# MoE routing: rank matmuls folded onto a per-partition prefix of the assignment mask, and Vector-engine bookkeeping moved off the critical path

A Trainium2 kernel in raw Bass, reviewed for correctness before it was run.

## The reference

~~~python
import math
import jax, jax.numpy as jnp
from jax import lax
import numpy as np
D_MODEL = 1024
BATCH = 1
SEQ = 128
DEPTH = 2
DEC_BATCH = 1
DEC_SEQ = 512
PAST_LEN = 128
GRID_W = 64
H_A = 4
DQK_A = 64
DV_A = 128
QK_W_A = H_A * 2 * DQK_A
W_A = H_A * DV_A
G_B = 4
DG_B = 64
W_B = G_B * DG_B
CHUNK_B = 128
H_C = 4
DK_C = 64
DV_C = 64
WK_C = H_C * DK_C
W_C = H_C * DV_C
CHUNK_C = 64
MIX_W = W_A + W_B + W_C
OFF_QA = 0
OFF_KA = OFF_QA + QK_W_A
OFF_VA = OFF_KA + QK_W_A
OFF_UB = OFF_VA + W_A
OFF_VB = OFF_UB + W_B
OFF_IC = OFF_VB + W_B
OFF_FC = OFF_IC + W_C
OFF_QC = OFF_FC + 2 * WK_C
OFF_GC = OFF_QC + 2 * WK_C
N_IN = OFF_GC + W_C
Q_BLOCK = 128
ROPE_THETA = 10000.0
N_EXP = 16
N_GROUP = 4
EXP_PER_GROUP = N_EXP // N_GROUP
TOP_K = 2
GROUP_TOP = 2
D_FF_E = 512
MOE_BLOCK = 128
LN_EPS = 1e-5
ALPHA = (2 * DEPTH) ** 0.25
BETA = (8 * DEPTH) ** -0.25
kernel_name = 'hybrid_diffusion_step'
def layer_norm(x, g, b):
    xf = x.astype(jnp.float32)
    mu = xf.mean(-1, keepdims=True)
    var = jnp.square(xf - mu).mean(-1, keepdims=True)
    y = (xf - mu) * lax.rsqrt(var + LN_EPS)
    return (y * g.astype(jnp.float32) + b.astype(jnp.float32)).astype(x.dtype)
def rms_norm(x, g):
    xf = x.astype(jnp.float32)
    y = xf * lax.rsqrt(jnp.mean(xf * xf, -1, keepdims=True) + LN_EPS)
    return (y * g.astype(jnp.float32)).astype(x.dtype)
def ada_modulation(cond, w, b):
    m = jax.nn.silu(cond) @ w + b
    return m.reshape(cond.shape[0], 6, D_MODEL)
def modulate(x, shift, scale):
    return x * (1 + scale[:, None, :]) + shift[:, None, :]
def axial_rope(x):
    L = x.shape[1]
    rows_n = L // GRID_W
    row = jnp.repeat(jnp.arange(rows_n), GRID_W).astype(jnp.float32)
    col = jnp.tile(jnp.arange(GRID_W), rows_n).astype(jnp.float32)
    half = DQK_A // 2
    quarter = half // 2
    inv = ROPE_THETA ** (-jnp.arange(quarter, dtype=jnp.float32) / quarter)
    def rot(xp, pos):
        ang = pos[:, None] * inv
        cos = jnp.cos(ang)[None, :, None, None, :]
        sin = jnp.sin(ang)[None, :, None, None, :]
        x1, x2 = xp[..., :quarter], xp[..., quarter:]
        return jnp.concatenate([x1 * cos - x2 * sin, x2 * cos + x1 * sin], -1)
    out = jnp.concatenate([rot(x[..., :half], row), rot(x[..., half:], col)], -1)
    return out.astype(x.dtype)
def attn_split(proj):
    B, L = proj.shape[:2]
    q = proj[..., OFF_QA:OFF_QA + QK_W_A].reshape(B, L, H_A, 2, DQK_A)
    k = proj[..., OFF_KA:OFF_KA + QK_W_A].reshape(B, L, H_A, 2, DQK_A)
    v = proj[..., OFF_VA:OFF_VA + W_A].reshape(B, L, H_A, DV_A)
    return q, k, v
def diff_attention(q, k, v, lam):
    B, Lq = q.shape[:2]
    nb = Lq // Q_BLOCK
    qb = q.reshape(B, nb, Q_BLOCK, H_A, 2, DQK_A).swapaxes(0, 1)
    scale = DQK_A ** -0.5
    def one(qblk):
        s = jnp.einsum('bqhmd,bkhmd->bhmqk', qblk, k).astype(jnp.float32) * scale
        p = jax.nn.softmax(s, axis=-1)
        pd = p[:, :, 0] - lam * p[:, :, 1]
        return jnp.einsum('bhqk,bkhe->bqhe', pd.astype(v.dtype), v)
    o = lax.map(one, qb)
    return o.swapaxes(0, 1).reshape(B, Lq, H_A, DV_A)
def diff_attn_out(o, g, lam_init):
    B, L = o.shape[:2]
    return (rms_norm(o, g) * (1.0 - lam_init)).reshape(B, L, W_A)
def chunk_mlp(proj, ln_g, ln_b, w_s, b_s):
    B, L = proj.shape[:2]
    u = jax.nn.gelu(proj[..., OFF_UB:OFF_UB + W_B])
    v = layer_norm(jax.nn.gelu(proj[..., OFF_VB:OFF_VB + W_B]), ln_g, ln_b)
    vr = v.reshape(B, L // CHUNK_B, CHUNK_B, G_B, DG_B)
    mixed = jnp.einsum('gij,bnjgd->bnigd', w_s, vr) + b_s.T[None, None, :, :, None]
    return u * mixed.reshape(B, L, W_B)
def hgrn_lower_bounds(lb_logits):
    p = jax.nn.softmax(lb_logits.astype(jnp.float32), axis=1)
    cs = jnp.cumsum(p, axis=1)
    return cs - cs[:, :1]
def hgrn_scan(q, k, logf, i, s0):
    B, L = q.shape[:2]
    n = L // CHUNK_C
    def chunks(t):
        return t.astype(jnp.float32).reshape(B, n, CHUNK_C, *t.shape[2:]).swapaxes(0, 1)
    mask = jnp.tril(jnp.ones((CHUNK_C, CHUNK_C), bool))[None, :, :, None, None]
    def step(S, inp):
        qc, kc, gc, ic = inp
        b = jnp.cumsum(gc, axis=1)
        o_inter = jnp.einsum('bthd,bhde->bthe', qc * jnp.exp(b), S)
        diff = b[:, :, None] - b[:, None, :]
        dec = jnp.exp(jnp.where(mask, diff, -jnp.inf))
        a = jnp.einsum('bthd,bshd,btshd->bhts', qc, kc, dec)
        o_intra = jnp.einsum('bhts,bshe->bthe', a, ic)
        b_last = b[:, -1]
        S_new = jnp.exp(b_last)[..., None] * S + jnp.einsum(
            'bshd,bshe->bhde', kc * jnp.exp(b_last[:, None] - b), ic)
        return S_new, o_inter + o_intra
    s_fin, o = lax.scan(step, s0.astype(jnp.float32), (chunks(q), chunks(k), chunks(logf), chunks(i)))
    return o.swapaxes(0, 1).reshape(B, L, H_C, DV_C), s_fin
def hgrn_mixer(proj, lb, norm_g, s_fwd0, s_bwd0):
    B, L = proj.shape[:2]
    i = proj[..., OFF_IC:OFF_IC + W_C].reshape(B, L, H_C, DV_C)
    gate = proj[..., OFF_GC:OFF_GC + W_C]
    outs = []
    states = []
    for d, s0 in enumerate((s_fwd0, s_bwd0)):
        fpre = proj[..., OFF_FC + d * WK_C:OFF_FC + (d + 1) * WK_C].astype(jnp.float32)
        q = proj[..., OFF_QC + d * WK_C:OFF_QC + (d + 1) * WK_C].reshape(B, L, H_C, DK_C)
        f = lb[d] + (1.0 - lb[d]) * jax.nn.sigmoid(fpre)
        logf = jnp.log(f).reshape(B, L, H_C, DK_C)
        k = (1.0 - f).reshape(B, L, H_C, DK_C)
        ii = i
        if d == 1:
            q, k, logf, ii = jnp.flip(q, 1), jnp.flip(k, 1), jnp.flip(logf, 1), jnp.flip(ii, 1)
        o, s = hgrn_scan(q, k, logf, ii, s0)
        if d == 1:
            o = jnp.flip(o, 1)
        outs.append(o)
        states.append(s)
    o = rms_norm(outs[0] + outs[1], norm_g.reshape(H_C, DV_C)).astype(proj.dtype)
    o = o.reshape(B, L, W_C) * jax.nn.silu(gate)
    return o, jnp.stack(states, axis=1)
def moe_ffn(h, w_router, router_bias, wg, wu, wd):
    B, L, D = h.shape
    T = B * L
    xt = h.reshape(T, D)
    scores = jax.nn.sigmoid((xt @ w_router).astype(jnp.float32))
    sel = scores + router_bias.astype(jnp.float32)
    gscore = lax.top_k(sel.reshape(T, N_GROUP, EXP_PER_GROUP), GROUP_TOP)[0].sum(-1)
    gbest = jnp.argmax(gscore, axis=-1)
    in_grp = (jnp.arange(N_EXP) // EXP_PER_GROUP)[None, :] == gbest[:, None]
    _, eidx = lax.top_k(jnp.where(in_grp, sel, -jnp.inf), TOP_K)
    wsel = jnp.take_along_axis(scores, eidx, axis=-1)
    wsel = wsel / wsel.sum(-1, keepdims=True)
    A = T * TOP_K
    e_flat = eidx.reshape(-1)
    t_flat = jnp.repeat(jnp.arange(T, dtype=jnp.int32), TOP_K)
    w_flat = wsel.reshape(-1)
    order = jnp.argsort(e_flat)
    e_s, t_s, w_s = e_flat[order], t_flat[order], w_flat[order]
    counts = jax.ops.segment_sum(jnp.ones((A,), jnp.int32), e_flat, num_segments=N_EXP)
    starts = jnp.cumsum(counts) - counts
    pcounts = (counts + MOE_BLOCK - 1) // MOE_BLOCK * MOE_BLOCK
    pends = jnp.cumsum(pcounts)
    pstarts = pends - pcounts
    dest = pstarts[e_s] + jnp.arange(A, dtype=jnp.int32) - starts[e_s]
    n_blocks = (A + MOE_BLOCK - 1) // MOE_BLOCK + N_EXP
    n_rows = n_blocks * MOE_BLOCK
    row_tok = jnp.zeros((n_rows,), jnp.int32).at[dest].set(t_s)
    row_w = jnp.zeros((n_rows,), jnp.float32).at[dest].set(w_s)
    block_e = jnp.minimum(
        jnp.searchsorted(pends, jnp.arange(n_blocks, dtype=jnp.int32) * MOE_BLOCK, side='right'),
        N_EXP - 1)
    xb = xt[row_tok].reshape(n_blocks, MOE_BLOCK, D)
    def expert_block(args):
        xblk, e = args
        a = jax.nn.silu(xblk @ wg[e]) * (xblk @ wu[e])
        return a @ wd[e]
    yb = lax.map(expert_block, (xb, block_e)).reshape(n_rows, D)
    y = jax.ops.segment_sum(yb * row_w[:, None].astype(yb.dtype), row_tok, num_segments=T)
    return y.reshape(B, L, D)
def residual_ffn(x, m, mixed, w_out, ln_g, ln_b, w_router, router_bias, wg, wu, wd):
    x = layer_norm(ALPHA * x + m[:, 2][:, None, :] * (mixed @ w_out), ln_g[0], ln_b[0])
    h = modulate(x, m[:, 3], m[:, 4])
    y = moe_ffn(h, w_router, router_bias, wg, wu, wd)
    return layer_norm(ALPHA * x + m[:, 5][:, None, :] * y, ln_g[1], ln_b[1])
def setup_inputs(seed: int = 0) -> dict:
    key = jax.random.key(seed)
    ks = jax.random.split(key, 26)
    f32 = jnp.float32
    nrm = lambda k, s: jax.random.normal(k, s, f32)
    return {
        'x_prompt': nrm(ks[0], (BATCH, SEQ, D_MODEL)),
        'x_sample': nrm(ks[1], (DEC_BATCH, DEC_SEQ, D_MODEL)),
        'c': nrm(ks[2], (DEC_BATCH, D_MODEL)),
        'cache_k': nrm(ks[3], (DEC_BATCH, DEPTH, PAST_LEN, H_A, 2, DQK_A)),
        'cache_v': nrm(ks[4], (DEC_BATCH, DEPTH, PAST_LEN, H_A, DV_A)),
        'state_hgrn': 0.5 * nrm(ks[5], (DEC_BATCH, DEPTH, 2, H_C, DK_C, DV_C)),
        'c_ctx': nrm(ks[6], (D_MODEL,)),
        'w_ada': 0.5 * D_MODEL ** -0.5 * nrm(ks[7], (DEPTH, D_MODEL, 6 * D_MODEL)),
        'b_ada': 0.02 * nrm(ks[8], (DEPTH, 6 * D_MODEL)),
        'w_in': D_MODEL ** -0.5 * nrm(ks[9], (DEPTH, D_MODEL, N_IN)),
        'w_out': BETA * MIX_W ** -0.5 * nrm(ks[10], (DEPTH, MIX_W, D_MODEL)),
        'diff_lambda': 0.1 * nrm(ks[11], (DEPTH, 4, DQK_A)),
        'attn_norm_g': 1.0 + 0.02 * nrm(ks[12], (DEPTH, DV_A)),
        'mlp_ln_g': 1.0 + 0.02 * nrm(ks[13], (DEPTH, W_B)),
        'mlp_ln_b': 0.02 * nrm(ks[14], (DEPTH, W_B)),
        'w_spatial': CHUNK_B ** -0.5 * nrm(ks[15], (DEPTH, G_B, CHUNK_B, CHUNK_B)),
        'b_spatial': 1.0 + 0.02 * nrm(ks[16], (DEPTH, G_B, CHUNK_B)),
        'hgrn_lb': nrm(ks[17], (2, DEPTH, WK_C)),
        'hgrn_norm_g': 1.0 + 0.02 * nrm(ks[18], (DEPTH, W_C)),
        'ln_g': 1.0 + 0.02 * nrm(ks[19], (DEPTH, 2, D_MODEL)),
        'ln_b': 0.02 * nrm(ks[20], (DEPTH, 2, D_MODEL)),
        'w_router': D_MODEL ** -0.5 * nrm(ks[21], (D_MODEL, N_EXP)),
        'router_bias': 0.01 * nrm(ks[22], (N_EXP,)),
        'w_gate': D_MODEL ** -0.5 * nrm(ks[23], (DEPTH, N_EXP, D_MODEL, D_FF_E)),
        'w_up': D_MODEL ** -0.5 * nrm(ks[24], (DEPTH, N_EXP, D_MODEL, D_FF_E)),
        'w_down': BETA * D_FF_E ** -0.5 * nrm(ks[25], (DEPTH, N_EXP, D_FF_E, D_MODEL)),
    }
def reference(x_prompt, x_sample, c, cache_k, cache_v, state_hgrn, c_ctx, w_ada, b_ada, w_in, w_out,
              diff_lambda, attn_norm_g, mlp_ln_g, mlp_ln_b, w_spatial, b_spatial, hgrn_lb, hgrn_norm_g,
              ln_g, ln_b, w_router, router_bias, w_gate, w_up, w_down):
    lb_all = hgrn_lower_bounds(hgrn_lb)
    xp, xs = x_prompt, x_sample
    zero_state = jnp.zeros((xp.shape[0], H_C, DK_C, DV_C), jnp.float32)
    new_k, new_v, new_s = [], [], []
    for l in range(DEPTH):
        lam_init = 0.8 - 0.6 * math.exp(-0.3 * l)
        dl = diff_lambda[l].astype(jnp.float32)
        lam = jnp.exp(jnp.sum(dl[0] * dl[1])) - jnp.exp(jnp.sum(dl[2] * dl[3])) + lam_init
        m_p = ada_modulation(c_ctx[None, :], w_ada[l], b_ada[l])
        h = modulate(xp, m_p[:, 0], m_p[:, 1])
        proj = h @ w_in[l]
        q, k, v = attn_split(proj)
        o_a = diff_attn_out(diff_attention(q, k, v, lam), attn_norm_g[l], lam_init)
        o_b = chunk_mlp(proj, mlp_ln_g[l], mlp_ln_b[l], w_spatial[l], b_spatial[l])
        o_c, s_ctx = hgrn_mixer(proj, lb_all[:, l], hgrn_norm_g[l], zero_state, zero_state)
        mixed = jnp.concatenate([o_a.astype(proj.dtype), o_b, o_c], axis=-1)
        xp = residual_ffn(xp, m_p, mixed, w_out[l], ln_g[l], ln_b[l], w_router, router_bias,
                          w_gate[l], w_up[l], w_down[l])
        new_k.append(k)
        new_v.append(v)
        new_s.append(s_ctx.astype(xp.dtype))
        m_s = ada_modulation(c, w_ada[l], b_ada[l])
        h = modulate(xs, m_s[:, 0], m_s[:, 1])
        proj = h @ w_in[l]
        q, k, v = attn_split(proj)
        q, k = axial_rope(q), axial_rope(k)
        k_all = jnp.concatenate([cache_k[:, l].astype(k.dtype), k], axis=1)
        v_all = jnp.concatenate([cache_v[:, l].astype(v.dtype), v], axis=1)
        o_a = diff_attn_out(diff_attention(q, k_all, v_all, lam), attn_norm_g[l], lam_init)
        o_b = chunk_mlp(proj, mlp_ln_g[l], mlp_ln_b[l], w_spatial[l], b_spatial[l])
        o_c, _ = hgrn_mixer(proj, lb_all[:, l], hgrn_norm_g[l], state_hgrn[:, l, 0], state_hgrn[:, l, 1])
        mixed = jnp.concatenate([o_a.astype(proj.dtype), o_b, o_c], axis=-1)
        xs = residual_ffn(xs, m_s, mixed, w_out[l], ln_g[l], ln_b[l], w_router, router_bias,
                          w_gate[l], w_up[l], w_down[l])
    return (xp, xs, jnp.stack(new_k, axis=1), jnp.stack(new_v, axis=1), jnp.stack(new_s, axis=1))
_drawn_inputs = setup_inputs
def setup_inputs(seed=0):
    import zlib
    import numpy as np
    out = dict(_drawn_inputs(seed))
    spreads = {}
    factors = {'cache_k': 3.676,
     'cache_v': 3.416,
     'state_hgrn': 8.0,
     'diff_lambda': 5.68,
     'attn_norm_g': 30.709,
     'mlp_ln_g': 37.9,
     'mlp_ln_b': 39.354,
     'b_spatial': 37.042,
     'hgrn_norm_g': 40.309}
    for name, (base, spread) in spreads.items():
        noise = np.random.default_rng([zlib.crc32(name.encode()), seed]).standard_normal(out[name].shape)
        drawn = base * np.exp(spread * noise) if base else spread * noise
        out[name] = __import__('jax').numpy.asarray(drawn.astype(out[name].dtype))
    for name, factor in factors.items():
        out[name] = (out[name] * factor).astype(out[name].dtype)
    return out
~~~

## The kernel before

This version passed the check below.

Parts that the change does not touch are left out, as marked.

~~~python
import math
from contextlib import ExitStack
import concourse.bass as bass
from concourse import mybir
from concourse.alu_op_type import AluOpType as ALU
ACT = mybir.ActivationFunctionType
AXX = mybir.AxisListType.X
F32 = mybir.dt.float32
I32 = mybir.dt.int32
U8 = mybir.dt.uint8
P = 128
D = 1024
DEPTH = 2
NT = 5
T = NT * P
KD = D // P
NIN = 3584
HA = 4
DQ = 64
SCALE = DQ ** -0.5
HC = 4
JOBS = [0, 2, 1, 3]
UNITS = [
    [(10, 0, 0), (11, 1, 1), (12, 2, 2), (13, 3, 3), (14, 4, 4), (15, 5, 6), (16, 7, 8)],
    *[[(n, 0, 0), (n + 1, 1, 1), (n + 2, 2, 2), (n + 3, 3, 4), (n + 4, 5, 6), (n + 5, 7, 8)] for n in (17, 23, 29)]]
LEVELS = [64, 32, 16, 8, 4, 2, 1]
NL = len(LEVELS)
GB = 4
NE = 16
DFF = 512
OVB = 9
NB = NE + OVB
NEG = 1e30
ALPHA = (2 * DEPTH) ** 0.25
EPS = 1e-5
W = 512
SLOT = KD * W
COLS = {"F": 2304, "Q": 2816, "I": 2048, "G": 3328, "UV": 1536, "VA": 1024, "KA": 512, "QA": 0}
N_PJ, N_PJA, N_PJV, N_TR, N_VAR, N_ROW = 45, 35, 10, 30, 2 + 3 * NT, 16
# ... lines 40 to 47 left out
def build_program(nc, A):
    with ExitStack() as ctx:
        def sb(name, shape, dt=F32):
            return ctx.enter_context(nc.sbuf_tensor("sb_" + name, shape, dt))
        def sem(name):
            return ctx.enter_context(nc.semaphore(name))
        def dram(name, shape):
            return nc.dram_tensor(name, shape, F32, kind="Internal").ap()
# ... lines 56 to 61 left out
        gate_mod = sb("gate_mod", [P, 2, D])
        cst = sb("cst", [P, C_END])
        masks = sb("masks", [P, 2 * NL + 1, P], U8)
        prm = sb("prm", [P, 1412])
# ... lines 66 to 71 left out
        psum = ctx.enter_context(nc.psum_tensor("psum", [P, 4096], F32))
        ident = cst[:, C_ID:C_ID + P]
        def nat(u):
            return x[:, u % 5, (u // 5) * 512:(u // 5) * 512 + 512]
        ar = arena
        def view(off, n, pattern=None, **kw):
            v = ar[:, off:off + n]
            return v.rearrange(pattern, **kw) if pattern else v
        HG = 5120
# ... lines 81 to 83 left out
        BW = NT * (P + 1)
# ... lines 85 to 92 left out
        AT = view(HG + 12825, 2560, "p (r h t) -> p r h t", r=2, h=2)
        AT2 = view(HG + 12825, 2560)
        S = view(HG + 15385, 1792, "p (r s e) -> p r s e", r=2, s=7)
# ... lines 96 to 140 left out
        def sm(n):
            o[0] += n
            return small[:, o[0] - n:o[0]]
        lbt = sm(DEPTH * 4).rearrange("p (l c) -> p l c", l=DEPTH)
        lbx = sm(DEPTH * 4).rearrange("p (l c) -> p l c", l=DEPTH)
        lbm, lb, omlb, nomlb = sm(4), sm(4), sm(4), sm(4)
        lams, lamn, lamn_l, oml, oml_l = sm(DEPTH * 2), sm(DEPTH), sm(1), sm(DEPTH), sm(1)
        eB = sm(20).rearrange("p (c w) -> p c w", c=4)
        stats = sm(60).rearrange("p (t s f) -> p t s f", t=NT, s=2)
        mv = sm(10).rearrange("p (t f) -> p t f", t=NT)
        rstd = sm(NT)
        ms, rs, msa, rsa = sm(20), sm(20), sm(20), sm(20)
        nmx, negm = sm(2), sm(40)
        Z, rZ, cc = sm(40), sm(40), sm(20)
        score = sm(80).rearrange("p (t e) -> p t e", t=NT)
        gt = sm(20).rearrange("p (t g) -> p t g", t=NT)
        ovc, ovi, ovx = sm(NE), sm(NE), sm(NE)
        wt = sm(10).rearrange("p (t k) -> p t k", t=NT)
        psn = sm(10).rearrange("p (t k) -> p t k", t=NT)
        wsum = sm(NT)
        mhalf = sm(20)
        spare = sm(OVB)
        posi = ismall[:, 0:10].rearrange("p (t k) -> p t k", t=NT)
        rowi, blki = ismall[:, 50:60], sb("blki", [P, 10], I32)[:]
        rowf, blkf = sm(10), sm(10)
        ids = ismall[:, 10:10 + NB]
        novi = ismall[:, 36:37]
        bexi = ismall[:, 40:40 + OVB]
        R = [view(25884 + 80 * i, 80, "p (t e) -> p t e", t=NT) for i in range(12)]
        R9 = view(25884 + 960, OVB * NE, "p (j e) -> p j e", j=OVB)
        R9s = view(25884 + 960 + 144, OVB)
        lamb = view(12288, DEPTH * 4 * 64, "p (l f d) -> p l f d", l=DEPTH, f=4)
        maskf = view(14336, (2 * NL + 1) * P, "p (m t) -> p m t", m=2 * NL + 1)
        lamp = view(13312, DEPTH * 2 * 64, "p (l f d) -> p l f d", l=DEPTH, f=2)
        x_in, consts, lam_in = sem("x_in"), sem("consts"), sem("lam_in")
        bias_in = sem("bias_in")
        cond_ready, ada_mm, ada_free = sem("cond_ready"), sem("ada_mm"), sem("ada_free")
        ada_ready, mod_out = sem("ada_ready"), sem("mod_out")
        zero_out = sem("zero_out")
        pe_setup, lb_exp, setup_done = sem("pe_setup"), sem("lb_exp"), sem("setup_done")
        lbs_ready = sem("lbs_ready")
        landedA = [sem(f"landedA{j}") for j in range(3)]
        landedB = [sem(f"landedB{j}") for j in range(3)]
        landed_m, landed_h = sem("landed_m"), [sem("landed_h0"), sem("landed_h1")]
        row_mm, row_sum, bias2_in, m25_out = sem("row_mm"), sem("row_sum"), sem("bias2_in"), sem("m25_out")
        slots_free = sem("slots_free")
        x_ready, x_spilled, x_back = sem("x_ready"), sem("x_spilled"), sem("x_back")
        m01_in, m2_in, prm_in, ln1_in = sem("m01_in"), sem("m2_in"), sem("prm_in"), sem("ln1_in")
        m34_in, m5_in, ln2_in, kv_in = sem("m34_in"), sem("m5_in"), sem("ln2_in"), sem("kv_in")
        h_ready, tr_done, tr_evac = sem("h_ready"), sem("tr_done"), sem("tr_evac")
        pj_done, pjA, pjV = sem("pj_done"), sem("pjA_evac"), sem("pjV_evac")
        f_ready, g_ready, k_ready = sem("f_ready"), sem("g_ready"), sem("k_ready")
        D_ready, E_ready, Q_ready, K_ready = sem("D_ready"), sem("E_ready"), sem("Q_ready"), sem("K_ready")
        lv_mm, lv_acc, at_zero = sem("lv_mm"), sem("lv_acc"), sem("at_zero")
# ... lines 195 to 204 left out
        h_stored = [sem("h_stored0"), sem("h_stored1")]
        rt_mm, rt_score, m_ready, rank_mm = sem("rt_mm"), sem("rt_score"), sem("m_ready"), sem("rank_mm")
        pos_ready, at_ready, id_mm, ids_ready = sem("pos_ready"), sem("at_ready"), sem("id_mm"), sem("ids_ready")
        xg_in = [sem("xg_in0"), sem("xg_in1")]
        xT_done, xT_act, xT_dve = sem("xT_done"), sem("xT_act"), sem("xT_dve")
# ... lines 210 to 221 left out
        PRE = 2
# ... lines 223 to 314 left out
        def _(pe):
# ... lines 316 to 332 left out
            with pe.Fori(0, DEPTH) as l:
# ... lines 334 to 374 left out
                for ci, c in enumerate(JOBS):
# ... lines 376 to 419 left out
                    if dr == 1:
                        pe.wait_ge(s_ready, nth(l, 4, ci + 1))
                        pe.wait_ge(Q_ready, nth(l, 32, 8 * ci + 8))
                        for h in range(2):
                            r = slice(64 * h, 64 * h + 64)
                            for w in range(NT):
# ... lines 426 to 431 left out
                                pe.matmul(out, qf[r, pair, tk], S[r, 0, ent[0], :], start=False, stop=False)
                                mm = pe.matmul(out, qf[r, 2 + pair, tk], S[r, 1, ent[1], :], start=False, stop=True)
                            mm.then_inc(o_mm, 1)
                pe.wait_ge(o_evac, nth(l, 4, 4))
# ... lines 436 to 447 left out
                for t in range(NT):
                    for g in range(GB):
                        out = psum[:, 1536 + t * 256 + g * 64:1536 + t * 256 + g * 64 + 64]
                        mm = pe.matmul(out, wsT[:, g, :], uv[:, t, 256 + g * 64:256 + g * 64 + 64], start=True, stop=True)
                mm.then_inc(sp_mm, 1)
                def region(n):
# ... lines 454 to 456 left out
                def scores(n):
# ... lines 458 to 463 left out
                    for i, (m, a, b) in enumerate(parts):
# ... lines 465 to 467 left out
                        mm = pe.matmul(region(n)[:, m * 640 + a:m * 640 + b], qT[r, h, t * P:(t + 1) * P],
                                       kT[r, h, k0 + a:k0 + b], start=True, stop=True)
                        if i == 0:
                            mm.then_inc(sc_first, 1)
# ... lines 472 to 517 left out
                def router(t):
                    pe.wait_ge(h_ready, nth(l, 2 * NT, NT + t + 1))
                    tile_transposes(2 * NT + t, [hh[:, t % 2, k * P:(k + 1) * P] for k in range(KD)])
                    pe.wait_ge(tr_evac, nth(l, N_TR, 4 * NT + 2 * t + 2))
                    for k in range(KD):
                        mm = pe.matmul(bank(3)[:, t * NE:(t + 1) * NE], hTt[:, k, :], rw[:, k, :],
                                       start=k == 0, stop=k == KD - 1)
                    mm.then_inc(rt_mm, 1)
                for t in range(NT):
                    pe.wait_ge(tr_evac, nth(l, N_TR, 2 * NT + 2 * t + 2))
                    for half in range(2):
                        n = 35 + 2 * t + half
                        if n >= 38:
                            bank_free(n)
                        w = s3(slotA((7 + half) % 3))
                        for k in range(KD):
                            mm = pe.matmul(bank(n % 3), hT[:, k, t * P:(t + 1) * P], w[:, k, :],
                                           start=k == 0, stop=k == KD - 1)
                        mm.then_inc(pj_done, 1)
                    if t >= 2:
                        router(t - 2)
                router(NT - 2)
                router(NT - 1)
                pe.wait_ge(m_ready, l + 1)
                M = R[0]
                for t in range(NT):
                    for u in range(t + 1):
                        tri = cst[:, C_TRI + (P if u < t else 0):C_TRI + (P if u < t else 0) + P]
                        pe.matmul(bank(4)[:, t * NE:(t + 1) * NE], tri, M[:, u, :], start=u == 0, stop=u == t)
                for u in range(NT):
                    mm = pe.matmul(bank(4)[:, 80:96], cst[:, C_TRI + P:C_TRI + 2 * P], M[:, u, :],
                                   start=u == 0, stop=u == NT - 1)
                mm.then_inc(rank_mm, 1)
                pe.wait_ge(at_ready, l + 1)
                for a in range(2 * NT):
                    mm = pe.matmul(bank(5)[:, 0:NB], at_row[:, a, :], at_block[:, a, :],
                                   start=a == 0, stop=a == 2 * NT - 1)
                mm.then_inc(id_mm, 1)
                with pe.Fori(0, NE // 2) as i:
                    def tokens_in(p):
                        pe.wait_ge(xg_in[p], l * 128 + i * 16 + 16)
                        if p:
                            pe.wait_ge(xT_dve, nth(l, NE // 2, i + 1))
                        for half in range(2):
                            for q in range(4):
                                k = 4 * half + q
                                mm = pe.transpose(bank(6 + half)[:, q * P:(q + 1) * P], xg[p][:, k * P:(k + 1) * P], ident)
                            mm.then_inc(xT_done, 1)
                    def weights(p, j):
                        base = loadsA(l, j, 3) if p == 0 else l * 128
                        pe.wait_ge((landedA, landedB)[p][j], base + i * 16 + 16)
                        return (slotA, slotB)[p](j)
                    def hidden(p, j, done):
                        w = s3(weights(p, j))
                        for k in range(KD):
                            mm = pe.matmul(bank(2 * p + j), xgT[p][:, k, :], w[:, k, :], start=k == 0, stop=k == KD - 1)
                        mm.then_inc(done, 1)
# ... lines 575 to 604 left out
                until(pe, yB_evac, nth(l, NE, NE + 2))
                nov = pe.value_load(novi[0:1, :], min_val=0, max_val=OVB)
                with pe.Fori(0, OVB) as j:
                    with pe.If(nov > j):
# ... lines 609 to 636 left out
                for t in range(NT):
# ... lines 638 to 641 left out
                    for half in range(2):
                        cs = slice(half * W, (half + 1) * W)
                        out = bank(2 * (t % 2) + half)
                        pe.matmul(out, by_weight[:, 2 * t, :], xg[t % 2][:, cs], start=True, stop=False)
                        mm = pe.matmul(out, by_weight[:, 2 * t + 1, :], yb[t % 2][:, cs], start=False, stop=True)
                    mm.then_inc(cmb_mm, 1)
        @block.scalar
        def _(act):
            act.dma_start(cst[:], A["cst"]).then_inc(consts, 16)
            act.dma_start(maskf, A["masks"]).then_inc(consts, 16)
            act.dma_start(rw[:], A["w_router"].rearrange("(k p) e -> p k e", p=P)).then_inc(consts, 16)
            act.dma_start(rbias[:], rows("router_bias", 0, NE)).then_inc(consts, 16)
            act.dma_start(lbt, A["lbT"]).then_inc(consts, 16)
            act.dma_start(lamb, bass.AP(A["diff_lambda"].tensor, 0, [[0, P], [1, DEPTH * 256]])
                          .rearrange("p (l f d) -> p l f d", l=DEPTH, f=4)).then_inc(lam_in, 16)
# ... lines 657 to 845 left out
        def _(gp):
# ... lines 847 to 850 left out
            gp.dma_start(bass.AP(exp_dram.tensor, NE * P * D, [[OVB * D, P], [256, OVB * D // 256], [1, 256]]),
                         zeros.unsqueeze(1).to_broadcast([P, OVB * D // 256, 256])).then_inc(zero_out, 16)
            gp.wait_ge(zero_out, 16)
            with gp.Fori(0, DEPTH) as l:
# ... lines 855 to 913 left out
                with gp.Fori(0, NE // 2) as i:
                    for p in range(2):
                        until(gp, xT_done, nth(l, 2 * NE, i * 4 + 2 * p + 2))
                        gp.tensor_copy(ismall[:, 60 + p:61 + p], ismall[:, bass.ds(i * 2 + (10 + p), 1)])
                        gp.drain()
                        gp.indirect_dma_start(xg[p], None, tok_dram,
                                              bass.IndirectOffsetOnAxis(ap=ismall[:, 60 + p:61 + p], axis=0)).then_inc(xg_in[p], 16)
                until(gp, xT_done, nth(l, 2 * NE, 2 * NE + 2 * PRE))
                nov = gp.value_load(novi[0:1, :], min_val=0, max_val=OVB)
                with gp.Fori(0, OVB) as j:
                    with gp.If(nov > j):
                        until(gp, ov_pe, l * (6 * OVB) + j * 6 + 1)
                        gp.tensor_copy(ismall[:, 62:63], ismall[:, bass.ds(j + (10 + NE), 1)])
                        gp.drain()
                        gp.indirect_dma_start(xg[0], None, tok_dram,
                                              bass.IndirectOffsetOnAxis(ap=ismall[:, 62:63], axis=0)).then_inc(ov_g, 16)
                        until(gp, ov_g, l * (16 * OVB) + j * 16 + 16)
                    with gp.Else():
                        gp.dma_start(spare[0:1, bass.ds(j, 1)], bass.AP(A["router_bias"].tensor, 0, [[1, 1], [1, 1]])).then_inc(ov_g, 16)
                until(gp, ov_g, l * (16 * OVB) + 16 * OVB)
                until(gp, y_stored[0], l * 128 + 144)
                until(gp, y_stored[1], l * 128 + 144)
                until(gp, ov_st, l * (16 * OVB) + 16 * OVB + 16)
                def fetch(t):
                    for q, dst in enumerate((xg[t % 2], yb[t % 2])):
                        gp.indirect_dma_start(dst, None, exp_dram,
                                              bass.IndirectOffsetOnAxis(ap=posi[:, t, q:q + 1], axis=0)).then_inc(cmb_in[t % 2], 16)
                fetch(0)
# ... lines 942 to 953 left out
        def _(v):
            dr_ = v.drain
            def tt(out, a, b, op=ALU.mult):
                return v.tensor_tensor(out, a, b, op)
            def ts(out, a, s1, s2=None, op0=ALU.mult, op1=ALU.add):
                return v.tensor_scalar(out, a, s1, None, op0) if s2 is None else v.tensor_scalar(out, a, s1, s2, op0, op1)
            def stt(out, a, s, b, op0, op1):
                return v.scalar_tensor_tensor(out, a, s, b, op0, op1)
            v.sem_inc(ada_free, 4)
            v.wait_ge(bias_in, 32)
            with v.Fori(0, DEPTH) as la:
                for j in range(4):
                    v.wait_ge(ada_mm, nth(la, 4, j + 5))
                    m_ = ar[0:2, bass.ds(la * (2 * D) + (SLOT + j * W), W)]
                    tt(m_, m_, bank(j)[0:2, :], ALU.add).then_inc(ada_free, 1)
            dr_()
# ... lines 970 to 972 left out
            v.tensor_copy(masks[:], maskf)
            v.tensor_copy(lbm, lbt[:, 0, :])
            for l_ in range(1, DEPTH):
                dr_()
                tt(lbm, lbm, lbt[:, l_, :], ALU.max)
            dr_()
            tt(lbx, lbt, lbm.unsqueeze(1).to_broadcast([P, DEPTH, 4]), ALU.subtract)
            tt(lamp[:, :, 0, :], lamb[:, :, 0, :], lamb[:, :, 1, :])
            tt(lamp[:, :, 1, :], lamb[:, :, 2, :], lamb[:, :, 3, :])
            dr_()
            v.tensor_reduce(lams.rearrange("p (l f) -> p l f", l=DEPTH), lamp, AXX, ALU.add).then_inc(lbs_ready, 1)
            v.wait_ge(lb_exp, 1)
            v.tensor_copy(lbm, lbx[:, 0, :])
            for l_ in range(1, DEPTH):
                dr_()
                tt(lbm, lbm, lbx[:, l_, :], ALU.add)
            dr_()
            v.reciprocal(lbm, lbm)
            dr_()
            tt(lbx, lbx, lbm.unsqueeze(1).to_broadcast([P, DEPTH, 4]))
            v.memset(lbt[:, 0, :], 0.0)
            for l_ in range(1, DEPTH):
                dr_()
                tt(lbt[:, l_, :], lbt[:, l_ - 1, :], lbx[:, l_, :], ALU.add)
            for l_ in range(DEPTH):
                dr_()
                tt(lamn[:, l_:l_ + 1], lams[:, 2 * l_ + 1:2 * l_ + 2], lams[:, 2 * l_:2 * l_ + 1], ALU.subtract)
                dr_()
                ts(lamn[:, l_:l_ + 1], lamn[:, l_:l_ + 1], -lam_init(l_), None, ALU.add)
                v.memset(oml[:, l_:l_ + 1], 1.0 - lam_init(l_))
            v.wait_ge(mod_out, 16)
            v.sem_inc(yB_evac, 2)
            v.sem_inc(ov_st, 16)
            v.sem_inc(y_stored[0], 16)
            v.sem_inc(y_stored[1], 16)
            v.wait_ge(x_in, 16)
            v.sem_inc(x_ready, NT)
            with v.Fori(0, DEPTH) as l:
                dr_()
                v.tensor_copy(lb, lbt[:, bass.ds(l, 1), :].rearrange("p l c -> p (l c)"))
                v.tensor_copy(lamn_l, lamn[:, bass.ds(l, 1)])
                v.tensor_copy(oml_l, oml[:, bass.ds(l, 1)])
                dr_()
                ts(omlb, lb, -1.0, 1.0)
                dr_()
                ts(nomlb, omlb, -1.0)
                def modulated(dst, t, m):
                    y = 0 if t == 0 else 1
                    stt(dst, m[:, y, 1, :], 1.0, x[:, t, :], ALU.add, ALU.mult)
                    dr_()
                    return tt(dst, dst, m[:, y, 0, :], ALU.add)
                v.wait_ge(m01_in, l * 16 + 16)
                for t in range(NT):
                    if t >= 2:
                        v.wait_ge(tr_done, nth(l, N_TR, 2 * (t - 1)))
                    v.wait_ge(x_ready, nth(l, NT, t + 1))
                    modulated(hin[:, t % 2, :], t, ishift).then_inc(h_ready, 1)
                dr_()
                v.wait_ge(tr_done, nth(l, N_TR, 10))
                v.memset(gpad[:, :, 0:1], 0.0)
                v.wait_ge(prm_in, nth(l, 96, 96))
                ts(ag, ag, oml_l)
                def w5(ap):
                    return ap.rearrange("p (w t) -> p w t", w=NT)
                def distance(ci, c, j, dst):
                    m = LEVELS[j]
                    nb = P // (2 * m)
                    b0 = 1 if c < 2 else 0
                    beta = bsum[:, ci % 2, :, b0:b0 + P].rearrange("p w (b u m) -> p w b u m", b=nb, u=2)
                    out = dst.rearrange("p (w b u m) -> p w b u m", w=NT, b=nb, u=2)
                    mid = bsum[:, ci % 2, :, 1:P + 1].rearrange("p w (b u m) -> p w b u m", b=nb, u=2)[:, :, :, 0, m - 1:m]
                    midb = mid.to_broadcast([P, NT, nb, m])
                    tt(out[:, :, :, 1, :], beta[:, :, :, 1, :], midb, ALU.subtract)
                    return tt(out[:, :, :, 0, :], midb, beta[:, :, :, 0, :], ALU.subtract)
                vg = uv[:, :, 256:512]
                def gmlp_norm(step):
                    if step == 0:
                        until(v, pjA, nth(l, N_PJA, 20))
                        for t in range(NT):
                            v.bn_stats(stats[:, t, 0, :], uv[:, t, 256:512])
                        dr_()
                        for t in range(NT):
                            v.bn_aggr(mv[:, t, :], stats[:, t, 0, :])
                        dr_()
                        ts(mv[:, :, 1], mv[:, :, 1], EPS, None, ALU.add)
                        dr_()
                        v.sem_inc(var_ready, 1)
                    elif step == 1:
                        v.wait_ge(rstd_ready, nth(l, N_VAR, 1))
                        for t in range(NT):
                            ts(uv[:, t, 256:512], uv[:, t, 256:512], mv[:, t, 0:1], rstd[:, t:t + 1], ALU.subtract, ALU.mult)
                    elif step == 2:
                        dr_()
                        tt(vg, vg, mg.unsqueeze(1).to_broadcast([P, NT, 256]))
                    elif step == 3:
                        dr_()
                        tt(vg, vg, mb.unsqueeze(1).to_broadcast([P, NT, 256]), ALU.add).then_inc(v_ready, 1)
                for ci, c in enumerate(JOBS):
                    pair, dr = c % 2, c // 2
# ... lines 1072 to 1081 left out
                    dr_()
                    ts(gpad[:, :, 1:P + 1], w5(kf[:, c]), omlb[:, c:c + 1], lb[:, c:c + 1]).then_inc(f_ready, 1)
                    dr_()
                    ts(kf[:, c], kf[:, c], nomlb[:, c:c + 1], omlb[:, c:c + 1]).then_inc(k_ready, 1)
                    v.wait_ge(g_ready, nth(l, 4, ci + 1))
                    v.tensor_tensor_scan(bsum2[:, ci % 2], cst[:, C_SCAN:C_SCAN + BW], gpad2, 0.0, ALU.mult, ALU.add)
                    dr_()
                    if ci:
# ... lines 1090 to 1094 left out
                    def take(j):
                        mk = masks[:, 0 if j == 0 else dr * NL + j, :].unsqueeze(1).to_broadcast([P, NT, P])
                        for h in range(2):
                            dr_()
# ... lines 1099 to 1118 left out
                    b0 = 1 if c < 2 else 0
                    tt(w5(Eb[:, 0]), bsum[:, ci % 2, :, P:P + 1].to_broadcast([P, NT, P]), bsum[:, ci % 2, :, b0:b0 + P],
                       ALU.subtract).then_inc(D_ready, 1)
                    v.wait_ge(E_ready, nth(l, 40, 10 * ci + (8 if c < 2 else 9)))
# ... lines 1123 to 1165 left out
                def maxima(n):
# ... lines 1167 to 1170 left out
                    dr_()
                    ts(negm[:, 2 * n:2 * n + 2], nmx, -SCALE).then_inc(nm_ready, 1)
                    dr_()
                sqa = view(HG + 13824 + 2560, 512)
# ... lines 1175 to 1184 left out
                for n in range(20):
# ... lines 1186 to 1201 left out
                    if n % 4 == 0 and n or n == 19:
# ... lines 1203 to 1205 left out
                        dr_()
                        tt(heads(oa[:, t, :]), heads(bank(6)), rz0.to_broadcast([P, HA, P])).then_inc(oa_evac, 1)
                        dr_()
                        tt(sqa, oa[:, t, :], oa[:, t, :])
                        dr_()
                        v.tensor_reduce(msa[:, 4 * t:4 * t + 4], heads(sqa), AXX, ALU.add)
                        dr_()
                        ts(msa[:, 4 * t:4 * t + 4], msa[:, 4 * t:4 * t + 4], 1.0 / P, EPS)
                        dr_()
                        v.sem_inc(var_ready, 1)
# ... lines 1216 to 1218 left out
                def variance(t):
                    dr_()
                    v.bn_aggr(mv[:, t, :], stats[:, t, :, :].rearrange("p s f -> p (s f)"))
                    dr_()
                    ts(mv[:, t, 1:2], mv[:, t, 1:2], EPS, None, ALU.add)
                    dr_()
                    v.sem_inc(var_ready, 1)
                def normalised(n, t):
                    v.wait_ge(rstd_ready, nth(l, N_VAR, n + t))
                    ts(x[:, t, :], x[:, t, :], mv[:, t, 0:1], rstd[:, t:t + 1], ALU.subtract, ALU.mult)
                    dr_()
                    return tt(x[:, t, :], x[:, t, :], lnb[:, 0, :])
# ... lines 1231 to 1261 left out
                v.sem_inc(x1_ready, 1)
                M, oh1, oh2, sel, key, eq, inm, pos, t1, t2 = R[0], R[1], R[2], R[3], R[4], R[5], R[6], R[7], R[8], R[9]
                g4 = [view(25884 + 800 + 20 * i, 20, "p (t g) -> p t g", t=NT) for i in range(8)]
                def over(v1, n=NE):
                    return v1.unsqueeze(1).to_broadcast([P, NT, n])
                def each_of(vt, n=NE):
                    return vt.to_broadcast([P, NT, n])
                v.wait_ge(rt_score, l + 1)
                tt(sel, score, over(rbias[:]), ALU.add)
# ... lines 1271 to 1276 left out
                tt(f(0), col(0), col(1), ALU.max)
                tt(f(1), col(0), col(1), ALU.min)
                tt(f(2), col(2), col(3), ALU.max)
                tt(f(3), col(2), col(3), ALU.min)
                dr_()
                tt(f(4), f(0), f(2), ALU.max)
                tt(f(5), f(0), f(2), ALU.min)
                tt(f(6), f(1), f(3), ALU.max)
                dr_()
# ... lines 1286 to 1289 left out
                def first_best(val, n, wts, best, eq_, onehot):
                    v.tensor_reduce(best, val, AXX, ALU.max)
                    dr_()
                    tt(eq_, val, best.unsqueeze(2).to_broadcast([P, NT, n]), ALU.is_equal)
                    dr_()
                    tt(eq_, eq_, over(wts, n))
                    dr_()
                    v.tensor_reduce(best, eq_, AXX, ALU.max)
                    dr_()
                    tt(onehot, eq_, best.unsqueeze(2).to_broadcast([P, NT, n]), ALU.is_equal)
                    dr_()
                bst = wsum
                first_best(gt, 4, cst[:, C_W4:C_W4 + 4], bst, g4[0], g4[1])
                inm4 = inm.rearrange("p t (g e) -> p (t g) e", g=4)
                v.tensor_copy(inm4, f(1).unsqueeze(2).to_broadcast([P, 20, 4]))
                dr_()
                tt(sel, sel, inm)
                ts(t1, inm, NEG, -NEG)
                dr_()
                tt(sel, sel, t1, ALU.add)
                dr_()
                first_best(sel, NE, cst[:, C_W16:C_W16 + NE], bst, key, oh1)
                stt(sel, oh1, -2 * NEG, sel, ALU.mult, ALU.add)
                dr_()
                first_best(sel, NE, cst[:, C_W16:C_W16 + NE], bst, key, oh2)
                tt(M, oh1, oh2, ALU.add).then_inc(m_ready, 1)
                for q, oh in enumerate((oh1, oh2)):
                    dr_()
                    tt(t1, oh, score)
                    dr_()
                    v.tensor_reduce(wt[:, :, q], t1, AXX, ALU.add)
                dr_()
                tt(wsum, wt[:, :, 0], wt[:, :, 1], ALU.add)
                dr_()
                v.reciprocal(wsum, wsum)
                dr_()
                tt(wt, wt, wsum.unsqueeze(2).to_broadcast([P, NT, 2]))
                v.wait_ge(rank_mm, l + 1)
                rank = bank(4)[:, 0:80].rearrange("p (t e) -> p t e", t=NT)
                cnt = bank(4)[:, 80:96]
                ts(ovc, cnt, 128.0, None, ALU.is_gt)
                for r_ in (256.0, 384.0, 512.0):
                    dr_()
                    stt(ovc, cnt, r_, ovc, ALU.is_gt, ALU.add)
                dr_()
                v.tensor_tensor_scan(ovi, cst[:, C_TRI + P:C_TRI + P + NE], ovc, 0.0, ALU.mult, ALU.add)
                dr_()
                tt(ovx, ovi, ovc, ALU.subtract)
                v.tensor_copy(novi, ovi[:, NE - 1:NE])
                tt(R9, ovi.unsqueeze(1).to_broadcast([P, OVB, NE]),
                   cst[:, C_IOTA:C_IOTA + OVB].unsqueeze(2).to_broadcast([P, OVB, NE]), ALU.is_le)
                dr_()
                v.tensor_reduce(R9s, R9, AXX, ALU.add)
                dr_()
                ts(R9s, R9s, float(NE - 1), None, ALU.min)
                dr_()
                v.tensor_copy(bexi, R9s)
                e128 = cst[:, C_E128:C_E128 + NE]
                ts(ovx, ovx, 128.0, float(NE * P - P))
                dr_()
                tt(ovx, ovx, e128, ALU.subtract)
                tt(pos, rank, over(e128), ALU.add)
                ts(t1, rank, 128.0, None, ALU.is_ge)
                dr_()
                tt(t1, t1, over(ovx))
                dr_()
                tt(pos, pos, t1, ALU.add)
                for q, oh in enumerate((oh1, oh2)):
                    dr_()
                    tt(t2, oh, pos)
                    dr_()
                    v.tensor_reduce(psn[:, :, q], t2, AXX, ALU.add)
                dr_()
                v.tensor_copy(posi, psn)
                dr_()
                v.sem_inc(pos_ready, 1)
                ts(rowi, ismall[:, 0:10], P - 1, None, ALU.bitwise_and)
                ts(blki, ismall[:, 0:10], 7, None, ALU.logical_shift_right)
                dr_()
                v.tensor_copy(rowf, rowi)
                v.tensor_copy(blkf, blki)
                dr_()
                for a in range(2 * NT):
                    tok = cst[:, C_TOK + a // 2:C_TOK + a // 2 + 1]
                    ts(at_row[:, a, :], cst[:, C_IOTA:C_IOTA + P], rowf[:, a:a + 1], None, ALU.is_equal)
                    ts(at_block[:, a, :], cst[:, C_IOTA:C_IOTA + NB], blkf[:, a:a + 1], tok, ALU.is_equal, ALU.mult)
                dr_()
                v.sem_inc(at_ready, 1)
                v.wait_ge(id_mm, l + 1)
                v.tensor_copy(ids, bank(5)[:, 0:NB])
                dr_()
                v.sem_inc(ids_ready, 1)
                with v.Fori(0, NE // 2) as i:
                    v.wait_ge(xT_done, nth(l, 2 * NE, i * 4 + 2 + 2 * PRE))
                    v.tensor_copy(xgT[0], psum[:, 3072:4096].rearrange("p (k t) -> p k t", k=KD)).then_inc(xT_dve, 1)
                    for p in range(2):
                        v.wait_ge(up_done, nth(l, NE, i * 2 + p + 1 + PRE))
                        v.wait_ge(sg_ready, nth(l, NE, i * 2 + p + 1))
                        tt(av[p], sg[p], bank(2 * p + 1)).then_inc(a_ready, 1)
                    for half in range(2):
                        v.wait_ge(y_done, nth(l, 2 * NE, i * 4 + 1 + half + 2 * PRE))
                        if half == 0:
                            v.wait_ge(y_stored[0], l * 128 + i * 16 + 16)
                        v.tensor_copy(yb[0][:, half * W:(half + 1) * W], bank(4 + half)).then_inc(yA_evac, 1)
                dr_()
                nov = v.value_load(novi[0:1, :], min_val=0, max_val=OVB)
                with v.Fori(0, OVB) as j:
                    with v.If(nov > j):
                        v.wait_ge(ov_pe, l * (6 * OVB) + j * 6 + 9)
                        v.wait_ge(ov_act, l * (4 * OVB) + j * 4 + 2)
                        tt(av[0], sg[0], bank(1)).then_inc(ov_dve, 1)
                    with v.Else():
                        v.drain()
# ... lines 1403 to 1420 left out
def shape_constants(np):
    c = np.zeros((P, C_END), np.float32)
    c[:, C_ID:C_ID + P] = np.eye(P)
    c[:, C_TRI:C_TRI + P] = np.triu(np.ones((P, P)), 1)
    c[:, C_TRI + P:C_TRI + 2 * P] = 1.0
    c[:, C_W4:C_W4 + 4] = np.arange(4, 0, -1)
    c[:, C_W16:C_W16 + NE] = np.arange(NE, 0, -1)
    c[:, C_E128:C_E128 + NE] = np.arange(NE) * P
    c[:, C_IOTA:C_IOTA + P] = np.arange(P)
    c[:, C_TOK:C_TOK + NT] = np.arange(P)[:, None] + P * np.arange(NT)[None]
    inv = (10000.0 ** (-np.arange(16, dtype=np.float32) / 16)).astype(np.float32)
    pos = np.arange(512)
    cos, sin = np.zeros((512, 64), np.float32), np.zeros((512, 64), np.float32)
    for half, q in enumerate((pos // 64, pos % 64)):
        ang = q[:, None].astype(np.float32) * inv
        o = half * 32
        cos[:, o:o + 16] = cos[:, o + 16:o + 32] = np.cos(ang)
# ... lines 1438 to 1443 left out
    m = np.zeros((P, 2 * NL + 1, P), np.float32)
    s, t = np.arange(P)[:, None], np.arange(P)[None]
    m[:, 0] = s == t
    for j, h in enumerate(LEVELS):
# ... lines 1448 to 1452 left out
def kernel(**inputs):
# ... lines 1454 to 1457 left out
    g = {k: np.asarray(a) for k, a in inputs.items()}
    cst, masks = shape_constants(np)
    cond = np.stack([g["c_ctx"], g["c"][0]])
    arrays = {
# ... lines 1462 to 1473 left out
        "state": g["state_hgrn"][0],
        "cst": cst, "masks": masks,
    }
    outs = {"y": (T, D), "new_k": (DEPTH, P, 512), "new_v": (DEPTH, P, 512), "new_s": (DEPTH, 2, HC, 64, 64)}
    nc = bacc.Bacc("TRN2", target_bir_lowering=False, num_devices=1)
    A = {}
    for name in arrays:
        arrays[name] = np.ascontiguousarray(arrays[name])
        A[name] = nc.dram_tensor(name, list(arrays[name].shape), mb.dt.from_np(arrays[name].dtype), kind="ExternalInput").ap()
    for name, shape in outs.items():
        A[name] = nc.dram_tensor(name, list(shape), mb.dt.float32, kind="ExternalOutput").ap()
# ... lines 1485 to 1491 left out
~~~

## The change

The twenty small rank and count matmuls per layer are replaced by two. The Vector engine builds `before`, a running sum of the assignment mask over token tiles. One all-ones matmul turns it into counts from earlier tiles plus the total, and one strict-triangle matmul adds the in-tile rank. The per-layer copies of `lb`, `lamn_l` and `oml_l` move behind the first modulation so that `h_ready` fires sooner. The overflow-block bookkeeping (`novi`, `R9`, `bexi`) moves behind `at_ready` so that the PE can start the id matmuls earlier, and `pos_ready` moves after it.

~~~diff
--- before.py
+++ after.py
@@ -166,8 +166,9 @@
         ids = ismall[:, 10:10 + NB]
         novi = ismall[:, 36:37]
         bexi = ismall[:, 40:40 + OVB]
         R = [view(25884 + 80 * i, 80, "p (t e) -> p t e", t=NT) for i in range(12)]
+        before = view(27300, 96)
         R9 = view(25884 + 960, OVB * NE, "p (j e) -> p j e", j=OVB)
         R9s = view(25884 + 960 + 144, OVB)
         lamb = view(12288, DEPTH * 4 * 64, "p (l f d) -> p l f d", l=DEPTH, f=4)
         maskf = view(14336, (2 * NL + 1) * P, "p (m t) -> p m t", m=2 * NL + 1)
@@ -538,17 +539,10 @@
                         router(t - 2)
                 router(NT - 2)
                 router(NT - 1)
                 pe.wait_ge(m_ready, l + 1)
-                M = R[0]
-                for t in range(NT):
-                    for u in range(t + 1):
-                        tri = cst[:, C_TRI + (P if u < t else 0):C_TRI + (P if u < t else 0) + P]
-                        pe.matmul(bank(4)[:, t * NE:(t + 1) * NE], tri, M[:, u, :], start=u == 0, stop=u == t)
-                for u in range(NT):
-                    mm = pe.matmul(bank(4)[:, 80:96], cst[:, C_TRI + P:C_TRI + 2 * P], M[:, u, :],
-                                   start=u == 0, stop=u == NT - 1)
-                mm.then_inc(rank_mm, 1)
+                pe.matmul(bank(4)[:, 0:96], cst[:, C_TRI + P:C_TRI + 2 * P], before, start=True, stop=False)
+                pe.matmul(bank(4)[:, 0:80], cst[:, C_TRI:C_TRI + P], view(25884, 80), start=False, stop=True).then_inc(rank_mm, 1)
                 pe.wait_ge(at_ready, l + 1)
                 for a in range(2 * NT):
                     mm = pe.matmul(bank(5)[:, 0:NB], at_row[:, a, :], at_block[:, a, :],
                                    start=a == 0, stop=a == 2 * NT - 1)
@@ -1007,16 +1001,8 @@
             v.sem_inc(y_stored[1], 16)
             v.wait_ge(x_in, 16)
             v.sem_inc(x_ready, NT)
             with v.Fori(0, DEPTH) as l:
-                dr_()
-                v.tensor_copy(lb, lbt[:, bass.ds(l, 1), :].rearrange("p l c -> p (l c)"))
-                v.tensor_copy(lamn_l, lamn[:, bass.ds(l, 1)])
-                v.tensor_copy(oml_l, oml[:, bass.ds(l, 1)])
-                dr_()
-                ts(omlb, lb, -1.0, 1.0)
-                dr_()
-                ts(nomlb, omlb, -1.0)
                 def modulated(dst, t, m):
                     y = 0 if t == 0 else 1
                     stt(dst, m[:, y, 1, :], 1.0, x[:, t, :], ALU.add, ALU.mult)
                     dr_()
@@ -1026,8 +1012,16 @@
                     if t >= 2:
                         v.wait_ge(tr_done, nth(l, N_TR, 2 * (t - 1)))
                     v.wait_ge(x_ready, nth(l, NT, t + 1))
                     modulated(hin[:, t % 2, :], t, ishift).then_inc(h_ready, 1)
+                dr_()
+                v.tensor_copy(lb, lbt[:, bass.ds(l, 1), :].rearrange("p l c -> p (l c)"))
+                v.tensor_copy(lamn_l, lamn[:, bass.ds(l, 1)])
+                v.tensor_copy(oml_l, oml[:, bass.ds(l, 1)])
+                dr_()
+                ts(omlb, lb, -1.0, 1.0)
+                dr_()
+                ts(nomlb, omlb, -1.0)
                 dr_()
                 v.wait_ge(tr_done, nth(l, N_TR, 10))
                 v.memset(gpad[:, :, 0:1], 0.0)
                 v.wait_ge(prm_in, nth(l, 96, 96))
@@ -1311,9 +1305,14 @@
                 first_best(sel, NE, cst[:, C_W16:C_W16 + NE], bst, key, oh1)
                 stt(sel, oh1, -2 * NEG, sel, ALU.mult, ALU.add)
                 dr_()
                 first_best(sel, NE, cst[:, C_W16:C_W16 + NE], bst, key, oh2)
-                tt(M, oh1, oh2, ALU.add).then_inc(m_ready, 1)
+                v.memset(before[:, 0:NE], 0.0)
+                tt(M, oh1, oh2, ALU.add)
+                for t in range(NT):
+                    dr_()
+                    a = tt(before[:, (t + 1) * NE:(t + 2) * NE], before[:, t * NE:(t + 1) * NE], M[:, t, :], ALU.add)
+                a.then_inc(m_ready, 1)
                 for q, oh in enumerate((oh1, oh2)):
                     dr_()
                     tt(t1, oh, score)
                     dr_()
@@ -1334,17 +1333,8 @@
                 dr_()
                 v.tensor_tensor_scan(ovi, cst[:, C_TRI + P:C_TRI + P + NE], ovc, 0.0, ALU.mult, ALU.add)
                 dr_()
                 tt(ovx, ovi, ovc, ALU.subtract)
-                v.tensor_copy(novi, ovi[:, NE - 1:NE])
-                tt(R9, ovi.unsqueeze(1).to_broadcast([P, OVB, NE]),
-                   cst[:, C_IOTA:C_IOTA + OVB].unsqueeze(2).to_broadcast([P, OVB, NE]), ALU.is_le)
-                dr_()
-                v.tensor_reduce(R9s, R9, AXX, ALU.add)
-                dr_()
-                ts(R9s, R9s, float(NE - 1), None, ALU.min)
-                dr_()
-                v.tensor_copy(bexi, R9s)
                 e128 = cst[:, C_E128:C_E128 + NE]
                 ts(ovx, ovx, 128.0, float(NE * P - P))
                 dr_()
                 tt(ovx, ovx, e128, ALU.subtract)
@@ -1361,9 +1351,8 @@
                     v.tensor_reduce(psn[:, :, q], t2, AXX, ALU.add)
                 dr_()
                 v.tensor_copy(posi, psn)
                 dr_()
-                v.sem_inc(pos_ready, 1)
                 ts(rowi, ismall[:, 0:10], P - 1, None, ALU.bitwise_and)
                 ts(blki, ismall[:, 0:10], 7, None, ALU.logical_shift_right)
                 dr_()
                 v.tensor_copy(rowf, rowi)
@@ -1374,8 +1363,19 @@
                     ts(at_row[:, a, :], cst[:, C_IOTA:C_IOTA + P], rowf[:, a:a + 1], None, ALU.is_equal)
                     ts(at_block[:, a, :], cst[:, C_IOTA:C_IOTA + NB], blkf[:, a:a + 1], tok, ALU.is_equal, ALU.mult)
                 dr_()
                 v.sem_inc(at_ready, 1)
+                v.tensor_copy(novi, ovi[:, NE - 1:NE])
+                tt(R9, ovi.unsqueeze(1).to_broadcast([P, OVB, NE]),
+                   cst[:, C_IOTA:C_IOTA + OVB].unsqueeze(2).to_broadcast([P, OVB, NE]), ALU.is_le)
+                dr_()
+                v.tensor_reduce(R9s, R9, AXX, ALU.add)
+                dr_()
+                ts(R9s, R9s, float(NE - 1), None, ALU.min)
+                dr_()
+                v.tensor_copy(bexi, R9s)
+                dr_()
+                v.sem_inc(pos_ready, 1)
                 v.wait_ge(id_mm, l + 1)
                 v.tensor_copy(ids, bank(5)[:, 0:NB])
                 dr_()
                 v.sem_inc(ids_ready, 1)
~~~

## The check

The check is the build for the chip, then a run in the instruction-level simulator with its race detector on. The run must end, and the outputs must be finite and agree with the reference within bounds. The ways it can end:

A. it passes
B. a data race: two accesses to the same memory (SBUF, PSUM or DRAM) that nothing orders, a PSUM bank conflict among them
C. a semaphore race: a wait that different increments can meet, or an increment or clear that is not ordered with a wait and can change what the wait sees
D. deadlock or hang: instructions wait on each other for ever, whether the build finds the cycle, the simulator stops, or the run times out
E. NaN or inf turns up in an output or on the way
F. wrong values: finite, but they differ from the reference by more than the check allows
G. a read of memory that was never written or still holds another tile's data, or an access out of bounds
H. the build refuses the kernel: no space, an operand or instruction that the hardware rules do not allow, or a check of the builder such as low-precision accumulation
I. the chip stops the program with an error

## The review, before the run

**Rank arithmetic.** `before` has six blocks of 16 columns. Block t holds the sum of `M[:, u, :]` for u < t, and block 5 holds the total. All-ones times `before` gives counts from earlier tiles in columns 0:80 and totals in 80:96. The second matmul adds `triu(…, 1)` times `M`, the exclusive rank inside the tile. `view(25884, 80)` is `R[0]` flattened as (t e), so its columns match. The old u < t, u == t and count matmuls give the same sums. All values are small integers, exact in fp32.

**PSUM bits.** The first matmul has `start=True` over 0:96 of bank 4. It clears the bank's bits and then sets those of its 96 columns. The second has `start=False` over 0:80, where every bit is set, so it adds. Columns 80:96 are complete but never see `stop=True`. The Trainium skill's PSUM page says the last-matmul flag has no observable effect and that a synchronised read of a partial sum is allowed. A stricter group check in the simulator is a small residual risk. `rank_mm` sits on the second matmul, and matmuls complete in order, so both results are covered.

**`before` and `M` on the Vector engine.** `first_best` ends in a drain. The memset of block 0 and `tt(M, oh1, oh2)` are disjoint, and each of the five adds is preceded by `dr_()`. `m_ready` rises once per trip, on the last add, against `pe.wait_ge(m_ready, l + 1)`. That add follows drains after `M`, so `M` is covered too. In trip 1 the memset cannot overtake the PE's trip-0 read, because the Vector engine waited on `rank_mm`.

**Address of `before`.** It occupies arena columns 27300 to 27396. `R` ends at 26844, `R9` at 26988 and `R9s` at 26997, so these do not overlap. The arena size and several other views are not shown. The memset runs after `rt_score`, when all router transposes are done. Only a DMA buffer placed there could still be in flight.

**`R9` moved after `at_ready`.** The PE may now read `at_row` and `at_block` while the Vector engine writes 26844 to 26997. This is safe only if those two views lie elsewhere. Previously `R9` was finished before `at_row` was written, so an overlap would have been harmless. Their placement is not shown. This place deserves the least trust.

**`novi` and `bexi`.** They are now written after `at_ready`. The PE's `value_load(novi…)` comes after the expert loop, where it waited on `xT_dve`, which the Vector engine raises after the drain behind `bexi`. GpSimd needs `ids_ready` results before its gathers, and that is later still. A waiter on `pos_ready` now sees `posi`, `novi` and `bexi` all drained. An engine that took `bexi` on `at_ready` alone would race, but the shown code has none.

**Deadlock.** Between the old and new places of `pos_ready` the Vector engine executes no wait, so delaying the increment closes no cycle. The count stays one per layer. `ovi` lives in `small` and is not overwritten before its later use.

**`lb` block moved.** It keeps drains before it, between its dependent steps and after it. `modulated` uses none of these values. `ts(ag, ag, oml_l)` and the first use of `lb` and `omlb` come later. Writing them later in the trip only strengthens the order against readers of the previous trip.

**Lost drain at the top of the loop.** The first `stt` reads `x[:, t, :]`, guarded by `v.wait_ge(x_ready, nth(l, NT, t + 1))`. On trip 0, `x_in` covers it. On trip 1 it relies on `x_ready` being raised by the completed write of `x`, as the code's pattern suggests. The new drain before the `lbt` read covers the setup writes.

**Shapes and build.** Both matmuls have K = 128, M = 128 and N ≤ 96 in one bank. All Vector operands start at partition 0. `M` and `tri` have no remaining use in the visible PE code.

Chances: A 68%, B 13%, C 2%, D 2%, E 1%, F 5%, G 4%, H 4%, I 1%.

Forecast: A.

## The result

The version failed with a data race.

~~~text
RaceCondition: Single-core race (core 0)
READ(sb_small) without proper synchronization with prior op WRITE(sb_small) which is DVE instruction #523, but this READ is only synchronized with DVE instructions through #522.
Prior Instruction I-6786 : DVE TensorTensor out=[dt.float32@sb_small_set+491:[[640, 128], [1, 16]]] in=[dt.float32@sb_small_set+475:[[640, 128], [1, 16]], dt.float32@sb_small_set+459:[[640, 128], [1, 16]]] op=AluOpType.subtract 
Current Instruction I-6787 : DVE TensorScalarPtr out=[dt.float32@sb_small_set+491:[[640, 128], [1, 16]]] in=[dt.float32@sb_small_set+491:[[640, 128], [1, 16]], 128, 1920] op0=AluOpType.mult reverse0=False op1=AluOpType.add reverse1=False apply_transpose=False is_tensor_scalar_addr=False is_scalar_tensor_tensor=False is_tensor_tensor_scan=False negate_second_output=False 
~~~

## The repair

A later version passed the same check. Against the failing version:

~~~diff
--- before.py
+++ after.py
@@ -1328,18 +1328,19 @@
                 cnt = bank(4)[:, 80:96]
                 ts(ovc, cnt, 128.0, None, ALU.is_gt)
                 for r_ in (256.0, 384.0, 512.0):
                     dr_()
                     stt(ovc, cnt, r_, ovc, ALU.is_gt, ALU.add)
                 dr_()
                 v.tensor_tensor_scan(ovi, cst[:, C_TRI + P:C_TRI + P + NE], ovc, 0.0, ALU.mult, ALU.add)
                 dr_()
                 tt(ovx, ovi, ovc, ALU.subtract)
+                dr_()
                 e128 = cst[:, C_E128:C_E128 + NE]
                 ts(ovx, ovx, 128.0, float(NE * P - P))
                 dr_()
                 tt(ovx, ovx, e128, ALU.subtract)
                 tt(pos, rank, over(e128), ALU.add)
                 ts(t1, rank, 128.0, None, ALU.is_ge)
                 dr_()
                 tt(t1, t1, over(ovx))
                 dr_()
~~~

## Why

The fault is at the place the bookkeeping was moved from. Before the change, the Vector engine ran `tt(ovx, ovi, ovc, ALU.subtract)`, then the copy into `novi` and the compare into `R9`, then a `dr_()`, then two more steps with a `dr_()` each, and the copy into `bexi`. Only after these came `ts(ovx, ovx, 128.0, float(NE * P - P))`. The drains were written for the chain `R9`, `R9s`, `bexi`. All three also stood between the write of `ovx` and its next read, and no other drain did.

The change moved the block with all three drains to a point behind `v.sem_inc(at_ready, 1)`. The subtract into `ovx` is now followed directly by the multiply-add that reads `ovx`; the line `e128 = …` between them is a Python name and emits nothing. No drain and no semaphore wait separates the two instructions.

The tool's operands match this pair:

- `ovc, ovi, ovx = sm(NE), sm(NE), sm(NE)` allocates three neighbouring blocks of 16 columns in `small`. The message has inputs at 475 and 459 and the output at 491, which are `ovi`, `ovc` and `ovx`, with `AluOpType.subtract`.
- The current instruction reads and writes column 491 with immediates 128 and 1920. `float(NE * P - P)` is 16·128 − 128 = 1920.

The `dr_()` in front of the subtract covers the Vector instructions up to #522. The subtract is #523, and nothing covers it. The checker does not accept same-engine program order as an ordering for a read after a write.

The repair adds one line, `dr_()`, directly after `tt(ovx, ovi, ovc, ALU.subtract)`. That restores the separation the moved block used to give. It cures the fault: the engine now finishes the write before the read starts. Every other line of the repair hunk is context.

The later version passed the same check, and its printed difference is this line alone. So the rest of the change was accepted as it stands: the two rank matmuls, the position of `before` at column 27300, the moved `lb` block, the later `pos_ready`, and `R9` being written while the PE may read `at_row` and `at_block`.

The evidence does not settle what values the failing version would have produced, since the run ended at the race.

## On a chip

Harm on a chip is possible: the Trainium skill's VectorE page reports stale reads between two consecutive Vector instructions with no semaphore or other instruction between them, though it did not measure this 16-column fp32 pair. By the code, a stale `ovx` would reach `pos` only through `tt(t1, t1, over(ovx))`, where `t1` marks ranks of 128 or more, so a finite stale value could misplace tokens of an expert that overflows its first block. Whether these inputs have such an expert is not shown.

## The review in hindsight

The review examined the moved block mainly at its destination. Under "`R9` moved after `at_ready`" it wrote "This is safe only if those two views lie elsewhere" and named that the place of least trust. It also noted that "`ovi` lives in `small` and is not overwritten before its later use". It did not ask whether the lines left behind needed the drains that went with the block. It did ask that question for the other moved block, under "Lost drain at the top of the loop", but not for this one.

The hunk shows the fault without a run. The context line `tt(ovx, ovi, ovc, ALU.subtract)` stands above nine removed lines, three of them `dr_()`. Below them `ts(ovx, ovx, 128.0, float(NE * P - P))` remains. Reading the kept lines as neighbours puts a write and a read of `ovx` side by side. The 13% given to B has no reason in the text that points at `ovx`; the race suspicions written out concerned arena overlaps, waiters on other engines and the write of `x` behind `x_ready`.

## What to carry to other kernels

When a block that contains drains or waits is moved, join the line before the gap to the line after it and check that pair for a shared operand. A drain written for one chain may be the only thing that orders another. Two consecutive Vector instructions with a read after a write need a drain or a semaphore wait of their own: the race detector rejected such a pair here, and the VectorE page reports stale reads in such pairs on trn2.
